# A change to a kernel

A Trainium2 kernel in Tile. Each change is traced through the code before it is run; then its result is given, and at the end why.

## The reference

~~~python
import numpy as np
def setup_inputs():
    n_experts, capacity, hidden, expert_hidden = 8, 256, 512, 2048
    return {
        "x": np.random.randn(n_experts, capacity, hidden).astype(np.float32),
        "w1": np.random.randn(n_experts, hidden, expert_hidden).astype(np.float32),
        "w2": np.random.randn(n_experts, expert_hidden, hidden).astype(np.float32),
        "b1": np.random.randn(n_experts, expert_hidden).astype(np.float32),
        "b2": np.random.randn(n_experts, hidden).astype(np.float32),
    }
def reference(x: np.ndarray, w1: np.ndarray, w2: np.ndarray,
              b1: np.ndarray, b2: np.ndarray) -> np.ndarray:
    h = np.matmul(x, w1) + b1[:, np.newaxis, :]
    h = np.maximum(h, 0)
    return (np.matmul(h, w2) + b2[:, np.newaxis, :]).astype(np.float32)
import numpy as _np_drawn
_drawn = setup_inputs
def setup_inputs():
    _np_drawn.random.seed(5911908)
    return _drawn()
~~~

## The kernel

This version passes the check below.

~~~python
from contextlib import ExitStack
import concourse.bass as bass
import concourse.tile as tile
from concourse import bass_utils, mybir
from concourse._compat import with_exitstack
@with_exitstack
def kernel_body(
    ctx: ExitStack,
    tc: tile.TileContext,
    x: bass.AP,
    w1: bass.AP,
    w2: bass.AP,
    b1: bass.AP,
    b2: bass.AP,
    out: bass.AP,
):
    nc = tc.nc
    fp32 = mybir.dt.float32
    fp16 = mybir.dt.float16
    relu = mybir.ActivationFunctionType.Relu
    PE = mybir.EngineType.PE
    E, T, H = x.shape
    M = w1.shape[2]
    P = 128
    nTB = T // P
    nKC = H // P
    nJ = M // P
    half = nJ // 2
    B = 32
    nB = P // B
    LAG = 3
    NW = 3
    NPH = 4
    GROUPS = {0: 4, 4: 2}
    HALVED = (E - 2, E - 1)
    X_LOADS = {2: 2, 4: 4}
    group_of = {first + i: (first, n) for first, n in GROUPS.items() for i in range(n)}
    def sbuf(name, shape, dtype):
        return ctx.enter_context(nc.sbuf_tensor(name, shape, dtype))
    def sem(name):
        return ctx.enter_context(nc.semaphore(name=name))
    ones1 = sbuf("ones1", [1, P], fp16)
    warm = sbuf("warm", [1, P], fp16)
    b2_sb = sbuf("b2_sb", [1, E * H], fp16)
    b1_rows = sbuf("b1_rows", [E * nB, M // nB], fp32)
    b1T = sbuf("b1T", [P, nJ * B + nB - 1], fp32)
    w1_sb = sbuf("w1_sb", [P, NW * nKC * M], fp16)
    w2_sb = sbuf("w2_sb", [P, NW * nJ * H], fp16)
    xT = sbuf("xT", [P, 2 * nKC * T], fp16)
    hT = sbuf("hT", [P, (LAG + 1) * nJ * T], fp16)
    x32 = [sbuf(f"x32_{e}", [P, nTB, H], fp32) for e in range(2)]
    x16 = {}
    for e in range(2):
        x16[e] = (sbuf(f"x_{e}", [P, nTB, H], fp16), 0, nTB)
    x_group = {}
    for first, n in X_LOADS.items():
        R = n * T // P
        x_group[first] = sbuf(f"x_{first}", [P, R, H], fp16)
        for i in range(n):
            x16[first + i] = (x_group[first], i * (P // n), R)
    results = {}
    for first, n in GROUPS.items():
        t = sbuf(f"out_{first}", [P, n * nTB, H], fp32)
        for i in range(n):
            results[first + i] = t
    results[E - 2], results[E - 1] = x32
    ph = ctx.enter_context(nc.psum_tensor("ph", [P, NPH, H], fp32))
    po = ctx.enter_context(nc.psum_tensor("po", [P, 2 * nTB * H], fp32))
    landed = {}
    def load(engine, key, **kw):
        landed[key] = sem(f"d_{key}")
        engine.dma_start(**kw).then_inc(landed[key], 16)
    s_xT = sem("xT")
    s_ph = sem("ph")
    s_credit = sem("ph_free")
    s_po = sem("po")
    s_out = [sem(f"out{tb}") for tb in range(nTB)]
    s_go = sem("weights")
    s_last = sem("last_stores")
    nc.vector.sem_inc(s_last, 16 * len(HALVED))
    def transposes(e):
        t, p0, R = x16[e]
        n = R // nTB
        if e >= 2:
            first = max(f for f in X_LOADS if f <= e)
            nc.vector.wait_ge(landed[f"x{first}"], 16)
            nc.vector.wait_ge(s_ph, nJ * (e - 1))
        mine = xT[:, e % 2 * nKC * T : (e % 2 + 1) * nKC * T].rearrange("p (kc t) -> p kc t", kc=nKC)
        last = None
        for g in range(T // R // B):
            src = t[p0 + B * g : p0 + B * (g + 1)]
            for b in range(nB):
                block = src[:, :, b * (H // nB) : (b + 1) * (H // nB)].rearrange(
                    "p (n tb) (i kc) -> p tb kc n i", tb=nTB, kc=nKC)
                dst = mine[b * B : (b + 1) * B].rearrange(
                    "p kc (tb g i n) -> p tb g kc n i", tb=nTB, i=B, n=n)
                if n == 1:
                    last = nc.vector.transpose(out=dst[:, :, g, :, 0, :], in_=block[:, :, :, 0, :])
                    continue
                for tb in range(nTB):
                    last = nc.vector.transpose(out=dst[:, tb, g], in_=block[:, tb])
        return last
    nc.vector.memset(ones1[:], 1.0)
    tc.keep_in_program_order(nc.scalar.activation(out=warm[:], in_=ones1[:], func=relu))
    tc.keep_in_program_order(nc.scalar.dma_start(
        out=b1_rows[:], in_=b1.rearrange("e (b i) -> (e b) i", b=nB)))
    for e in range(2):
        nc.sync.dma_start(out=x32[e][:], in_=x[e].rearrange("(p tb) h -> p tb h", tb=nTB))
    for e in range(2):
        nc.vector.tensor_copy(out=x16[e][0][:], in_=x32[e][:])
        if e == 0:
            transposes(e)
    for b in range(nB):
        nc.vector.transpose(
            out=b1T[b * B : (b + 1) * B, nB - 1 - b : nB - 1 - b + nJ * B],
            in_=b1_rows[:].rearrange("r (i j) -> r j i", j=nJ),
        )
    section = ctx.enter_context(ExitStack())
    by_hand = section.enter_context(tc.tile_critical(
        sync_engine=mybir.EngineType.SP, no_gpsimd_drain=True))
    def load_x(first):
        n = X_LOADS[first]
        R = n * T // P
        load(nc.gpsimd, f"x{first}", out=x_group[first][:],
             in_=x[first : first + n].rearrange("e (p r) h -> (e p) r h", r=R))
    def load_w1(e):
        if e >= NW:
            nc.gpsimd.wait_ge(s_ph, nJ * (e - NW + 1))
        at = e % NW * nKC * M
        load(nc.gpsimd, f"w1_{e}",
             out=w1_sb[:, at : at + nKC * M].rearrange("p (kc m) -> p kc m", kc=nKC),
             in_=w1[e].rearrange("(p kc) m -> p kc m", kc=nKC))
    def load_w2(e):
        if e >= NW:
            nc.gpsimd.wait_ge(s_po, nTB * (e - NW + 1))
        dst = w2_sb[:, e % NW * nJ * H : (e % NW + 1) * nJ * H].rearrange("p (j h) -> p j h", j=nJ)
        src = w2[e].rearrange("(p j) h -> p j h", j=nJ)
        size = half if e in HALVED else nJ
        for lo in range(0, nJ, size):
            load(nc.gpsimd, f"w2_{e}_{lo}", out=dst[:, lo : lo + size], in_=src[:, lo : lo + size])
    def flush(first):
        n = GROUPS[first]
        for tb in range(nTB):
            nc.gpsimd.wait_ge(s_out[tb], first + n)
        load(nc.gpsimd, f"out{first}", in_=results[first][:],
             out=out[first : first + n].rearrange("e (p r) h -> (e p) r h", r=n * nTB))
    load_w1(0)
    load(nc.gpsimd, "b2", out=b2_sb[:],
         in_=b2.rearrange("e h -> (e h)").rearrange("(o f) -> o f", o=1))
    for s in range(1, E + LAG - 1):
        if s < E:
            if s in X_LOADS:
                load_x(s)
            load_w1(s)
        if s >= LAG:
            load_w2(s - LAG)
    load_w2(E - 1)
    tc.wait_critical_data_deps()
    for first in GROUPS:
        flush(first)
    nc.vector.sem_inc(s_last, -16 * len(HALVED))
    nc.vector.sem_inc(s_xT, 1)
    def evict(e, tb):
        engine = nc.scalar if tb else nc.vector
        copy = nc.scalar.copy if tb else nc.vector.tensor_copy
        first, n = group_of.get(e, (e, 1))
        rows = P // n
        at = (e - first) * rows
        engine.wait_ge(s_po, nTB * e + tb + 1)
        for k in range(n):
            bank = (e % 2 * nTB + tb) * H
            last = copy(out=results[e][at : at + rows, k * nTB + tb, :],
                        in_=po[k * rows : (k + 1) * rows, bank : bank + H])
        last.then_inc(s_out[tb], 1)
    for s in range(E + LAG):
        if s + 1 < E:
            transposes(s + 1).then_inc(s_xT, 1)
        if s >= LAG:
            evict(s - LAG, 0)
    for s in range(E + LAG):
        if s < E:
            split = group_of.get(s, (s, 1))[1]
            if s > LAG:
                nc.scalar.wait_ge(s_po, nTB * (s - LAG))
            for j in range(nJ):
                at = (s % (LAG + 1) * nJ + j) * T
                bias_at = j * B + s * nB + nB - 1
                nc.scalar.wait_ge(s_ph, nJ * s + j + 1)
                nc.scalar.activation(
                    out=hT[:, at : at + T].rearrange("p (tb k i) -> p tb k i", tb=nTB, k=split),
                    in_=ph[:, j % NPH, 0:T].rearrange("p (tb i k) -> p tb k i", tb=nTB, k=split),
                    func=relu,
                    bias=b1T[:, bias_at : bias_at + 1],
                    scale=1.0,
                ).then_inc(s_credit, 1)
        if s >= LAG:
            evict(s - LAG, 1)
    def go(key, n=1):
        nc.sync.wait_ge(landed[key], 16)
        nc.sync.sem_inc(s_go, n)
    def store(e, p0, p1, engine):
        dst = out[e].rearrange("(p r) h -> p r h", r=nTB)
        engine.dma_start(out=dst[p0:p1], in_=results[e][p0:p1]).then_inc(s_last, 16)
    for s in range(E + LAG):
        if s == 0:
            nc.sync.wait_ge(landed["b2"], 16)
        if s < E:
            nc.sync.wait_ge(s_xT, s + 1)
            go(f"w1_{s}")
        e = s - LAG
        if e >= 2:
            for tb in range(nTB):
                nc.sync.wait_ge(s_out[tb], e - 1)
        if e >= 0 and e not in HALVED:
            go(f"w2_{e}_0", 2)
        elif e == E - 2:
            go(f"w2_{e}_0")
            go(f"w2_{e}_{half}")
        elif e == E - 1:
            go(f"w2_{e}_0")
            for tb in range(nTB):
                nc.sync.wait_ge(s_out[tb], e)
            store(E - 2, 0, P, nc.sync)
            go(f"w2_{e}_{half}")
    for tb in range(nTB):
        nc.sync.wait_ge(s_out[tb], E)
    store(E - 1, 0, P, nc.sync)
    for first in GROUPS:
        nc.sync.wait_ge(landed[f"out{first}"], 16)
    nc.tensor.sem_inc(s_credit, NPH)
    def take(s, n=1):
        nc.tensor.wait_ge(s, n).then_inc(s, -n)
    def at(value, most):
        return nc.tensor.snap(value.with_bounds(min_val=0, max_val=most))
    with nc.Fori(0, E + LAG, 1, engines=[PE]) as s:
        nc.tensor.wait_ge(s_credit, NPH)
        w_at = at(s % NW * (nKC * M), (NW - 1) * nKC * M)
        with nc.tensor.If(s < E):
            x_at = at((s & 1) * (nKC * T), nKC * T)
            take(s_go)
            with nc.Fori(w_at, w_at + nJ, half, engines=[PE]) as w_from:
                w_from = w_from.with_bounds(min_val=0, max_val=(NW - 1) * nKC * M + half)
                for j in range(half):
                    for kc in range(nKC):
                        last = nc.tensor.matmul(
                            ph[:, j % NPH, 0:T],
                            w1_sb[:, bass.ds(w_from + (kc * M + j), P, nJ)],
                            xT[:, bass.ds(x_at + kc * T, T)],
                            start=(kc == 0),
                            stop=(kc == nKC - 1),
                        )
                        if kc == 0:
                            last.wait_op(s_credit, j + 1, "sem-ge")
                    last.then_inc(s_ph, 1)
                nc.tensor.sem_inc(s_credit, -half)
        with nc.tensor.If(s >= LAG):
            b_at = at((s - LAG) * H, (E - 1) * H)
            h_at = at(((s + 1) & LAG) * (nJ * T), LAG * nJ * T)
            p_at = at(((s + 1) & 1) * (nTB * H), nTB * H)
            for lo in range(0, nJ, half):
                take(s_go)
                with nc.Fori(h_at, h_at + T, P, engines=[PE]) as h_from:
                    h_from = h_from.with_bounds(min_val=0, max_val=LAG * nJ * T + T - P)
                    o_at = at(p_at + (h_from & P) * (H // P), (2 * nTB - 1) * H)
                    bank = po[:, bass.ds(o_at, H)]
                    if lo == 0:
                        nc.tensor.matmul(bank, ones1[:], b2_sb[:, bass.ds(b_at, H)],
                                         start=True, stop=False)
                    for j in range(lo, lo + half):
                        last = nc.tensor.matmul(
                            bank,
                            hT[:, bass.ds(h_from + j * T, P)],
                            w2_sb[:, bass.ds(w_at + j * H, H)],
                            start=False,
                            stop=(j == nJ - 1),
                        )
                    if lo:
                        last.then_inc(s_po, 1)
    section.close()
    landing = nc.sync.nop().wait_op(s_last, 16 * len(HALVED), "sem-ge")
    tc.add_manual_dep(landing.ins, by_hand.name, mybir.DependencyInfo(
        mybir.DependencyClass.NoSync, mybir.DependencyReason.DATA), reason="behind the section")
_INS = ['x', 'w1', 'w2', 'b1', 'b2']
_OUTS = [((8, 256, 512), 'float32')]
def kernel(**inputs):
    import numpy as _np
    import concourse.bacc as _bacc
    import concourse.tile as _tile
    from concourse import mybir as _mybir
    from concourse.bass_utils import run_bass_kernel_spmd as _run
    nc = _bacc.Bacc("TRN2", target_bir_lowering=False, num_devices=1)
    arrays, args = {}, []
    for name in _INS:
        a = _np.ascontiguousarray(inputs[name])
        if a.dtype.kind in "iu":
            a = a.astype(_np.int64)
        arrays[f"in_{name}_dram"] = a
        args.append(nc.dram_tensor(f"in_{name}_dram", a.shape, _mybir.dt.from_np(a.dtype), kind="ExternalInput").ap())
    for i, (shape, dtype) in enumerate(_OUTS):
        dt = _mybir.dt.from_np(_np.dtype(dtype))
        args.append(nc.dram_tensor(f"out_{i}_dram", shape, dt, kind="ExternalOutput").ap())
    with _tile.TileContext(nc) as tc:
        kernel_body(tc, *args)
    r = _run(nc, [arrays], core_ids=[0])
    got = tuple(r.results[0][f"out_{i}_dram"] for i in range(len(_OUTS)))
    return got[0]
~~~

## The check

Each version is built for the chip and then run in the instruction-level simulator with its race detector on. The run must end, and the outputs must be finite and agree with the reference within bounds. A version can fail by a data race, a semaphore race, a deadlock, NaN or inf, wrong values, a read of memory that it has not written, or a refusal by the build. The simulator fills memory that was never written with NaN and refuses most reads of bytes that still belong to an earlier tile. Tile gives a tile its slot at its first write; tiles of one tag take their slots in the order in which the code first writes them, while other ready work may be reordered; a deadlock over slots is found when the kernel is built. The race detector takes semaphore waits and drains, with what follows from them, as order. Queue order serves between TensorE's matmuls and transposes, except in the row-tile case below; on another engine it does not order a compute instruction's write after an earlier compute instruction's read, whatever the distance. It also counts as data races, when nothing orders them, two engines on one PSUM bank and 32-partition quadrant, reads included; two matmuls from different row tiles of one tiling mode into one bank and quadrant; and two Pool instructions in which different Q7 cores both read or both write the same 16 partitions, the cores being counted from each operand's start partition. A wait on an engine's compute instruction covers its earlier compute instructions. Most reads of SBUF or PSUM bytes last written under another tensor's name are refused, padding included.

## Change 1, to the kernel above

~~~diff
--- before.py
+++ after.py
@@ -26,6 +26,7 @@
     nKC = H // P
     nJ = M // P
     half = nJ // 2
+    FIRST = 12
     B = 32
     nB = P // B
     LAG = 3
@@ -135,9 +136,9 @@
             nc.gpsimd.wait_ge(s_po, nTB * (e - NW + 1))
         dst = w2_sb[:, e % NW * nJ * H : (e % NW + 1) * nJ * H].rearrange("p (j h) -> p j h", j=nJ)
         src = w2[e].rearrange("(p j) h -> p j h", j=nJ)
-        size = half if e in HALVED else nJ
-        for lo in range(0, nJ, size):
-            load(nc.gpsimd, f"w2_{e}_{lo}", out=dst[:, lo : lo + size], in_=src[:, lo : lo + size])
+        cuts = (0, FIRST, nJ) if e in HALVED else (0, nJ)
+        for lo, hi in zip(cuts, cuts[1:]):
+            load(nc.gpsimd, f"w2_{e}_{lo}", out=dst[:, lo:hi], in_=src[:, lo:hi])
     def flush(first):
         n = GROUPS[first]
         for tb in range(nTB):
@@ -212,16 +213,16 @@
             for tb in range(nTB):
                 nc.sync.wait_ge(s_out[tb], e - 1)
         if e >= 0 and e not in HALVED:
-            go(f"w2_{e}_0", 2)
+            go(f"w2_{e}_0", 2 * nTB)
         elif e == E - 2:
             go(f"w2_{e}_0")
-            go(f"w2_{e}_{half}")
+            go(f"w2_{e}_{FIRST}", 2 * nTB - 1)
         elif e == E - 1:
             go(f"w2_{e}_0")
             for tb in range(nTB):
                 nc.sync.wait_ge(s_out[tb], e)
             store(E - 2, 0, P, nc.sync)
-            go(f"w2_{e}_{half}")
+            go(f"w2_{e}_{FIRST}", 2 * nTB - 1)
     for tb in range(nTB):
         nc.sync.wait_ge(s_out[tb], E)
     store(E - 1, 0, P, nc.sync)
@@ -257,25 +258,22 @@
             b_at = at((s - LAG) * H, (E - 1) * H)
             h_at = at(((s + 1) & LAG) * (nJ * T), LAG * nJ * T)
             p_at = at(((s + 1) & 1) * (nTB * H), nTB * H)
-            for lo in range(0, nJ, half):
-                take(s_go)
-                with nc.Fori(h_at, h_at + T, P, engines=[PE]) as h_from:
-                    h_from = h_from.with_bounds(min_val=0, max_val=LAG * nJ * T + T - P)
-                    o_at = at(p_at + (h_from & P) * (H // P), (2 * nTB - 1) * H)
-                    bank = po[:, bass.ds(o_at, H)]
-                    if lo == 0:
-                        nc.tensor.matmul(bank, ones1[:], b2_sb[:, bass.ds(b_at, H)],
-                                         start=True, stop=False)
-                    for j in range(lo, lo + half):
-                        last = nc.tensor.matmul(
-                            bank,
-                            hT[:, bass.ds(h_from + j * T, P)],
-                            w2_sb[:, bass.ds(w_at + j * H, H)],
-                            start=False,
-                            stop=(j == nJ - 1),
-                        )
-                    if lo:
-                        last.then_inc(s_po, 1)
+            with nc.Fori(h_at, h_at + T, P, engines=[PE]) as h_from:
+                h_from = h_from.with_bounds(min_val=0, max_val=LAG * nJ * T + T - P)
+                bank = po[:, bass.ds(p_at + (h_from & P) * (H // P), H)]
+                nc.tensor.matmul(bank, ones1[:], b2_sb[:, bass.ds(b_at, H)],
+                                 start=True, stop=False)
+                for j in range(nJ):
+                    if j in (0, FIRST):
+                        take(s_go)
+                    last = nc.tensor.matmul(
+                        bank,
+                        hT[:, bass.ds(h_from + j * T, P)],
+                        w2_sb[:, bass.ds(w_at + j * H, H)],
+                        start=False,
+                        stop=(j == nJ - 1),
+                    )
+                last.then_inc(s_po, 1)
     section.close()
     landing = nc.sync.nop().wait_op(s_last, 16 * len(HALVED), "sem-ge")
     tc.add_manual_dep(landing.ins, by_hand.name, mybir.DependencyInfo(
~~~

### Trace

1. The hunks, in order.
 - `FIRST = 12` is a new Python integer. No memory is touched.
 - `load_w2`: `cuts` replaces `size`. For experts 6 and 7 the pieces of `w2_sb` become j 0..11 and 12..15, under keys `w2_e_0` and `w2_e_12`.
 - `go(...)` on the SP queue: the `s_go` increments become 4 for plain experts, and 1 then 3 for experts 6 and 7.
 - The second-layer loop on TensorE: tb is now the only loop and all 16 j run inside it. `take(s_go)` moves inside, at j = 0 and j = 12, after the bias matmul. `bank` is addressed without `at(...)`. `s_po` is incremented once per tb.

2. Constants: E=8, T=256, H=512, M=2048, nTB=2, nKC=4, nJ=16, half=8, LAG=3, NW=3, NPH=4. `HALVED` is (6, 7).

3. Do the pieces cover `w2_sb`? For experts 6 and 7, `zip(cuts, cuts[1:])` gives (0,12) and (12,16), and for the others (0,16). The destination and source slices have equal shapes. The keys read by `go` are `w2_e_0` and `w2_e_{FIRST}`, and both exist in `landed`. No surviving line uses `w2_6_8`. `half` is still used in the first-layer loop and its credits. This hunk is consistent.

4. Do the tokens balance? Each second-layer step takes at j=0 and j=12 for both tb, which makes four. Plain experts receive 2*2=4, and halved experts receive 1+3=4. First-layer steps still take one and receive one. SP issues `w1_s` before the w2 tokens of step s, and TensorE takes in the same order, so the k-th take always follows the k-th token. For expert 6, take 1 follows `w2_6_0`. Take 2, at j=12, follows `w2_6_12`, and takes 3 and 4 use the rest of that increment. All increments come from SP in order and all decrements from TensorE, so no take can be met by a token for data that has not landed.

5. Can the last step deadlock? At s=10 SP gives one token, then waits for `s_out[tb]` >= 7, which is expert 6 evicted. Expert 6 was computed in TensorE step 9, whose four tokens SP issued at its own step 9. TensorE at step 10 runs tb 0 up to j=11 and stops at j=12 until SP has issued the store and three more tokens. Nothing that SP waits on needs those later matmuls. The step closes.

6. Is the accumulation intact? Each tb begins with `start=True` on its own 2 KiB bank, then runs 16 matmuls with `start=False`, the last with `stop`. Only one group is open at a time, and the two tb use separate banks. The value of `s_po` after expert e is still 2(e+1), so `evict`'s wait for 2e+tb+1 fits.

7. Is the new address legal? `p_at` is 0 or 1024 and `(h_from & P) * 4` is 0 or 512, so the offset is at most 1536 and the slice ends at 2048, the width of `po`. The values are in range. Whether the builder derives a tight bound for the unsnapped `&` is not shown by the printed lines.

8. What did the first `take` guard besides weights? On SP, for e >= 2, `nc.sync.wait_ge(s_out[tb], e - 1)` stands before the w2 `go`. It says that experts 0..e-2 have left PSUM. Expert e uses the same banks as e-2, because `bank = (e % 2 * nTB + tb) * H`. So that token also frees the banks. In the changed loop the `start=True` bias matmul is issued before `take(s_go)` at j=0, so for tb 0 it writes the bank before taking this step's w2 token. Does another wait order it after `evict(e-2, 0)` on VectorE?

9. Middle trip, s=5, e=2, with expert 0 as the previous user. TensorE took the `w1_5` token, which SP issued after `s_xT` >= 6. That sixth increment follows transposes(5), in VectorE's loop trip 4, and `evict(0, 0)` was issued in trip 3. A wait on an engine's compute instruction covers its earlier compute instructions, so this is ordered. The same holds for s=6 and s=7.

10. Trip s=8, e=5, with expert 3 as the previous user on bank 2. The test `s < E` is false, so there is no w1 token. VectorE trip 6 runs transposes(7), which carries the last `s_xT` increment of the loop, and only then `evict(3, 0)`, so `s_xT` >= 8 does not cover the eviction. The last token TensorE has taken is from step 7, where e=4 and SP waited only for `s_out` >= 3, meaning experts 0, 1 and 2. The top-of-step `wait_ge(s_credit, NPH)` covers ScalarE activations, and none of them waits on a VectorE eviction. The wait for `s_out` >= 4 sits behind the token taken after the bias matmul. Nothing orders this write against VectorE's `tensor_copy` reads of `po` for expert 3.

11. The tail repeats it. At s=9 the bias matmul for expert 6 is unordered with `evict(4, 0)`, since step 8's token promised only `s_out` >= 4. At s=10, expert 7 faces `evict(5, 0)` in the same way. For tb 1 the bias matmul comes after both takes of tb 0, so SP's wait on both `s_out` semaphores covers it.

12. Does timing rescue step 10? VectorE will probably have read expert 3 well before, since TensorE spends all of step 7 in between. Program order across engines is not order, however. The Trainium skill's PSUM page warns that a TensorE write and a VectorE read of one bank and quadrant must be kept apart by a semaphore, and the detector counts ordering rather than likelihood.

13. Does the bias matmul read safe data? `b2_sb` is covered at s=0 by SP's wait on `landed["b2"]` before the first token. `ones1` is written before the critical section. Only the bank write is exposed.

14. Weighing: weights, tokens, accumulation and addresses hold. The unsnapped PSUM offset leaves a small chance of a build refusal. The dominant finding is the bias matmul moved ahead of the token that frees its bank, first unguarded at s=8 on tb 0 and again at s=9 and s=10. The forecast is a data race on `po` between TensorE and VectorE.

Verdict before the run: it fails with a data race (chance of passing: 7 in 100).

### Result

The version failed with a data race.

~~~text
PsumBankConflict: PSUM bank conflict (core 0): PE WRITE(po) and the earlier DVE READ(po) both use PSUM bank 6, partitions 0-31, and nothing orders them: the earlier instruction is DVE instruction #116 and engine PE is only synchronized with DVE instructions through #115.
Prior Instruction I-233 : DVE TensorCopy wait:S[po]>=7 out=[dt.float32@out_0_set+393216:[[4096, 32], [1, 512]]] in=[dt.float32@po_set+1024:[[2048, 32], [1, 512]]] 
Current Instruction I-673 :  PE Matmult out=[dt.float32@po_set:R[PE_tmp_958][[2048, 128], [1, 512]]] in=[dt.float16@b2_sb_set:R[PE_tmp_966][[4096, 1], [1, 512]], dt.float16@ones1_set:[[128, 1], [1, 128]]] start_tensor_calc=True stop_tensor_calc=False tile_size=(32, 128) tile_position=(0, 0) 
~~~

## Trying a fix

Step 10 found this fault. The DVE TensorCopy waiting for po>=7 is evict(3, 0), reading po at offset 1024, bank 6; Matmult I-673 is the bias matmul for expert 5. A repair must take the first token of each tb before that matmul, which also cures step 11.

~~~diff
--- before.py
+++ after.py
@@ -262,8 +262,9 @@
                 h_from = h_from.with_bounds(min_val=0, max_val=LAG * nJ * T + T - P)
                 bank = po[:, bass.ds(p_at + (h_from & P) * (H // P), H)]
+                take(s_go)
                 nc.tensor.matmul(bank, ones1[:], b2_sb[:, bass.ds(b_at, H)],
                                  start=True, stop=False)
                 for j in range(nJ):
-                    if j in (0, FIRST):
+                    if j == FIRST:
                         take(s_go)
                     last = nc.tensor.matmul(
~~~

For expert 5 the first token follows SP's wait for both `s_out` semaphores to reach 4, so the eviction of expert 3 precedes the bias matmul; experts 6 and 7 follow alike. Each step still takes four tokens, and tb 0 still waits for the second piece at j=12. SP needs nothing from the delayed matmul, so no deadlock arises. The split tokens of steps 9 and 10 have not yet been run, a small remaining risk. Chance of passing: 94 in 100.

The patched version passed the check.

The run confirms the order on `po` and the split tokens of the last two steps; the patched version was not run on a chip. The patch cures the fault, giving up the bias matmul's start ahead of the w2 token. "must take the first token of each tb" is too strong: tb 0's takes already cover tb 1. "Each step still takes four tokens" holds for the second layer only; s=3 to 7 also take a w1 token. "SP needs nothing from the delayed matmul" is true only up to the tokens of the same step: SP's later waits on `s_out` do need the results that follow it.

## Why change 1 failed

The deciding rule is the one on the Trainium skill's PSUM page: guard PSUM by bank and quadrant with a semaphore. Before the change, `take(s_go)` stood ahead of the tb loop, so the token that SP issues after its `s_out` waits protected both bias matmuls. A chip has no order here either; an overlap raises `PSUM_COLLISION` and can spoil the read. How often that happens is not run.

The trace in hindsight. Step 10 decided it, with steps 8 and 9 preparing. Recounted, `s_xT` >= 6, 7 and 8 do cover `evict(0, 0)`, `evict(1, 0)` and `evict(2, 0)` for s=5, 6 and 7. Step 7's doubt about the unsnapped PSUM offset is settled: the build accepted it, and the patched version keeps that line. The further exposures of step 11, at s=9 and s=10, follow from the code but no message shows them; the repair covers them too. Step 12's guess that VectorE reads early fits the message, which names its read as the earlier access; how far ahead it comes is not shown.

To carry over. When a semaphore take is moved past an instruction, here a bias matmul, list everything its token vouches for, the release of the PSUM bank as well as the landed weights, and test the trips where another token no longer supplies the order by chance.
